# A change to a kernel

A Trainium2 kernel in raw Bass. Each change is traced through the code before it is run; then its result is given, and at the end why.

## The inputs

From the reference program:

~~~python
D_MODEL = 1024
BATCH = 1
SEQ = 512
DEPTH = 2
CHUNK = 64
N_META = 16
D_FF = 2816
N_BRANCH = 3
BRANCH_W = 512
RW_HEADS = 8
RW_HEAD = 64
RW_LORA_W = 64
RW_LORA_A = 64
RW_LORA_G = 128
RW_COLS = 3 * BRANCH_W + RW_LORA_W + RW_LORA_A + RW_LORA_G
RW_GN_EPS = 64e-5
ML_HEADS = 4
ML_HEAD = 128
ML_CONV = 4
ML_CHUNK = 64
ML_COLS = 4 * BRANCH_W + 2 * ML_HEADS
DSA_HEADS = 8
DSA_HEAD = 64
DSA_LATENT = 128
IDX_HEADS = 8
IDX_HEAD = 64
TOPK_MAX = 256
QBLOCK = 128
DSA_COLS = BRANCH_W + DSA_LATENT + IDX_HEADS * IDX_HEAD + IDX_HEAD + IDX_HEADS
GATE_COLS = N_BRANCH * D_MODEL
N_IN = RW_COLS + ML_COLS + DSA_COLS + GATE_COLS
NORM_EPS = 1e-6
kernel_name = "hybrid_rwkv7_mlstm_dsa_macaron_encoder"
_drawn_inputs = setup_inputs
def setup_inputs(seed: int = 0) -> dict:
    key = jax.random.key(seed)
    ks = iter(jax.random.split(key, 32))
    f32 = jnp.float32
    def nrm(shape, scale):
        return jax.random.normal(next(ks), shape, f32) * scale
    return {
        "x": nrm((BATCH, SEQ, D_MODEL), 1.0),
        "meta_tokens": nrm((N_META, D_MODEL), 1.0),
        "norm_gain": 1.0 + nrm((DEPTH, 6, D_MODEL), 0.02),
        "ffn_w_in": nrm((DEPTH, 2, D_MODEL, 2 * D_FF), D_MODEL ** -0.5),
        "ffn_w_out": nrm((DEPTH, 2, D_FF, D_MODEL), D_FF ** -0.5),
        "w_in": nrm((DEPTH, D_MODEL, N_IN), D_MODEL ** -0.5),
        "rw_mu": jax.random.uniform(next(ks), (DEPTH, RW_COLS), f32),
        "rw_w0": jnp.linspace(-6.5, -1.5, BRANCH_W, dtype=f32) + nrm((DEPTH, BRANCH_W), 0.1),
        "rw_w_up": nrm((DEPTH, RW_LORA_W, BRANCH_W), RW_LORA_W ** -0.5),
        "rw_a0": nrm((DEPTH, BRANCH_W), 0.1),
        "rw_a_up": nrm((DEPTH, RW_LORA_A, BRANCH_W), RW_LORA_A ** -0.5),
        "rw_g_up": nrm((DEPTH, RW_LORA_G, BRANCH_W), RW_LORA_G ** -0.5),
        "rw_k_k": 0.85 + nrm((DEPTH, BRANCH_W), 0.02),
        "rw_k_a": 1.0 + nrm((DEPTH, BRANCH_W), 0.02),
        "rw_r_k": nrm((DEPTH, RW_HEADS, RW_HEAD), 0.1),
        "rw_gn_gain": 1.0 + nrm((DEPTH, BRANCH_W), 0.02),
        "rw_gn_bias": nrm((DEPTH, BRANCH_W), 0.02),
        "ml_conv_w": nrm((DEPTH, ML_CONV, 2 * BRANCH_W), ML_CONV ** -0.5),
        "ml_conv_b": nrm((DEPTH, 2 * BRANCH_W), 0.02),
        "ml_i_bias": nrm((DEPTH, ML_HEADS), 0.1),
        "ml_f_bias": jnp.linspace(3.0, 6.0, ML_HEADS, dtype=f32) + nrm((DEPTH, ML_HEADS), 0.1),
        "ml_norm_gain": 1.0 + nrm((DEPTH, BRANCH_W), 0.02),
        "dsa_kv_norm": 1.0 + nrm((DEPTH, DSA_LATENT), 0.02),
        "dsa_w_uk": nrm((DEPTH, DSA_HEADS, DSA_HEAD, DSA_LATENT), DSA_HEAD ** -0.5),
        "dsa_w_uv": nrm((DEPTH, DSA_HEADS, DSA_LATENT, DSA_HEAD), DSA_LATENT ** -0.5),
        "w_branch": nrm((DEPTH, N_BRANCH, BRANCH_W, D_MODEL), BRANCH_W ** -0.5),
        "w_out": nrm((DEPTH, D_MODEL, D_MODEL), D_MODEL ** -0.5),
    }
def setup_inputs(seed=0):
    import zlib
    import numpy as np
    out = dict(_drawn_inputs(seed))
    spreads = {}
    factors = {'rw_k_k': 3.073,
     'rw_gn_gain': 2.938,
     'ml_conv_b': 2.812,
     'ml_i_bias': 64.0,
     'ml_norm_gain': 2.836,
     'dsa_kv_norm': 3.766}
    for name, (base, spread) in spreads.items():
        noise = np.random.default_rng([zlib.crc32(name.encode()), seed]).standard_normal(out[name].shape)
        drawn = base * np.exp(spread * noise) if base else spread * noise
        out[name] = __import__('jax').numpy.asarray(drawn.astype(out[name].dtype))
    for name, factor in factors.items():
        out[name] = (out[name] * factor).astype(out[name].dtype)
    return out
~~~

## The kernel

This version passes the check below. Parts that the changes do not touch are left out, as marked.

~~~python
import math
from contextlib import ExitStack
import numpy as np
import concourse.bass as bass
from concourse import mybir
F32 = mybir.dt.float32
F32R = mybir.dt.float32r
ALU = mybir.AluOpType
ACT = mybir.ActivationFunctionType
AX = mybir.AxisListType.X
ds = bass.ds
P = 128
D_MODEL, SEQ, N_META, DEPTH, D_FF = 1024, 512, 16, 2, 2816
T = SEQ + N_META
H2 = T // 2
KD = D_MODEL // P
# ... lines 17 to 33 left out
G_NORM, G_CONVW, G_CONVB, G_MU, G_W0, G_A0, G_KK, G_KA, G_RK, G_GG, G_GB, G_MLN, G_KVN = (
    0, 48, 80, 88, 102, 106, 110, 114, 118, 122, 126, 130, 134)
G_END = 135
# ... lines 37 to 41 left out
QT = [(0, N_META)] + [(N_META + P * j, P) for j in range(SEQ // P)]
ST_ = [(s, min(P, T - s)) for s in range(0, T, P)]
class Cut:
    def __init__(self, t0):
        self.t0 = t0
# ... lines 47 to 49 left out
    def of(self, ap):
        return ap[:, self.t0:T].rearrange("p (a n) -> p a n", a=self.a)
WHOLE, TOKENS = Cut(0), Cut(N_META)
# ... lines 53 to 66 left out
def build_program(nc, x, meta_tokens, norm_gain, ffn_w_in, ffn_w_out, w_in, rw_mu, rw_w0, rw_w_up,
# ... lines 68 to 71 left out
    with ctx:
# ... lines 73 to 77 left out
        def S(name):
            if name not in named:
                if len(named) == len(signals):
                    signals.append(sem(f"signal{len(signals)}"))
                named[name] = signals[len(named)]
            return named[name]
        def sb(stack, name, shape, dt=F32, side="left"):
            names[name] = names.get(name, 0) + 1
            return stack.enter_context(nc.sbuf_tensor(f"{name}_{names[name]}", shape, dt, side=side))
# ... lines 87 to 91 left out
        ssq = nc.alloc_sbuf_tensor_at("ssq", [P, 3, T], F32, offset=nc.sbuf_base - 3 * T * 4)
# ... lines 93 to 99 left out
        prm = sb(ctx, "prm", [P, G_END])
        rs = sb(ctx, "rs", [P, T])
# ... lines 102 to 104 left out
        act_evac, dve_evac = sem("act_evac"), sem("dve_evac")
# ... lines 106 to 140 left out
        class Params:
# ... lines 142 to 170 left out
            def out(self, v, bank):
                v.wait_ge(S("params_turned"), 1)
                nc.vector.tensor_copy(prm[:], bank[:, 0:G_END]).then_inc(S("params"), 1)
        def phase_start(st):
            xt = sb(st, "xt", [P, 5, D_MODEL])
            firstp = Params(st)
            with nc.Block() as block:
# ... lines 178 to 231 left out
                def _(v):
                    nc.vector.memset(fo[:], 0.0).then_inc(dve_own, 1)
                    nc.vector.memset(ssq[:], 0.0).then_inc(dve_own, 1)
# ... lines 235 to 240 left out
        class Lead:
# ... lines 242 to 248 left out
            def gain(self, k):
# ... lines 250 to 253 left out
            def scalar(self, act, between=None):
# ... lines 255 to 260 left out
                for k in range(KD):
                    act.wait_ge(S("h_new"), k + 1)
                    if self.later:
                        nc.scalar.activation(uh[:, k], h[:, k], ACT.Copy, scale=self.gain(k)).then_inc(S("u_high"), 1)
                    if k >= 2:
                        act.wait_ge(S("h_summed"), k - 1)
                    nc.scalar.activation(self.ring[k % 2], h[:, k], ACT.Square).then_inc(S("squares"), 1)
                    if between and self.later:
                        between(act, k)
                if self.later:
                    act.wait_ge(S("recip"), 2)
                    nc.scalar.activation(rs[:], rs[:], ACT.Sqrt).then_inc(S("rs"), 1)
                else:
                    self.root(act, 1)
                    for k in range(KD):
                        act.wait_ge(S("normed"), k + 1)
                        nc.scalar.activation(uh[:, k], self.ring[k % 4], ACT.Copy).then_inc(S("u_high"), 1)
                        if between:
                            between(act, k)
            def column_sums(self, src, first, last):
                for j, (t0, n) in enumerate(ST_):
                    ins = nc.tensor.matmul(self.sums[0:n, 64 * j:64 * j + 64], src[:, t0:t0 + n], ones[:, 0:64],
                                           start=first and j == 0, stop=last, skip_group_check=True)
                return ins
# ... lines 285 to 294 left out
            def tensor_post(self, pe):
                self.column_sums(ssq[:, 2], True, False)
                self.column_sums(ssq[:, 1], False, True).then_inc(S("summed"), 1)
# ... lines 298 to 300 left out
            def tensor_square(self, pe, k):
                pe.wait_ge(S("squares"), k + 1)
                if not self.later:
                    self.column_sums(self.ring[k % 2], k == 0, k == KD - 1).then_inc(S("h_summed"), 1)
# ... lines 305 to 310 left out
            def factor(self, v, own, x):
# ... lines 312 to 318 left out
            def vector(self, v):
# ... lines 320 to 325 left out
                def low(k):
                    v.wait_ge(S("u_high"), k + 1)
                    nc.vector.scalar_tensor_tensor(out=ul[:, k], in0=h[:, k], scalar=self.gain(k),
                                                   in1=uh[:, k].bitcast(F32), op0=ALU.mult, op1=ALU.subtract
                                                   ).then_inc(S("u_low"), 1)
                for k in range(KD):
                    own(nc.vector.tensor_tensor(fo[:, k], fo[:, k], self.spread, ALU.mult))
                    nc.vector.tensor_tensor(h[:, k], h[:, k], fo[:, k], ALU.add).then_inc(S("h_new"), 1)
# ... lines 334 to 340 left out
                if self.later:
                    own(nc.vector.tensor_scalar(halves(rs[:]), self.wide_sums, 1.0 / D_MODEL, EPS, ALU.mult, ALU.add))
                    v.sem_inc(S("sums_read"), 1)
                    nc.vector.reciprocal(rs[:], rs[:]).then_inc(S("recip"), 1)
# ... lines 345 to 347 left out
                def subtract(k):
# ... lines 349 to 372 left out
        class Out:
# ... lines 374 to 379 left out
            def put(self, act, m, ready):
                cut = self.cut
                ps = PS[:, 2 * (m % 4):2 * (m % 4) + cut.a, 0:cut.n]
                act.wait_ge(self.done, ready)
# ... lines 384 to 387 left out
                nc.scalar.activation(cut.of(ssq[:, m % 2]), ps, ACT.Square).then_inc(S("out_squares"), 1)
                nc.scalar.activation(cut.of(fo[:, m]), ps, ACT.Copy, scale=self.gs[:, m:m + 1]
                                     ).then_inc(S("out_put"), 1)
            def add(self, v):
                for m in range(1, KD - 1):
# ... lines 393 to 398 left out
                    nc.vector.tensor_tensor(ssq[:, 2, t], ssq[:, 2, t] if m > 1 else ssq[:, 0, t], ssq[:, m % 2, t],
                                            ALU.add).then_inc(S("added"), 1)
        def phase_ffn(hh, hl, l, which, pre, gain, cut):
            with ExitStack() as st:
# ... lines 403 to 416 left out
                with nc.Block() as block:
# ... lines 418 to 437 left out
                    def _(g):
                        def low(n, r, nk):
                            g.wait_ge(S("high"), n + 1)
                            g.sem_inc(S("pool_passed"), 1)
                            g.tensor_tensor(WL[:, r, 0:nk], W[:, r, 0:nk], WH[:, r, 0:nk].bitcast(F32), ALU.subtract
                                            ).then_inc(S("split"), 1)
# ... lines 444 to 457 left out
                        def tile(i, s):
                            pe.wait_ge(dve_evac, 4 * i + s + 1)
                            for q in range(2):
                                pe.wait_ge(S("split"), 8 * i + 2 * s + q + 1 + R)
                                for j in range(4):
                                    product(s, (2 * s + q) % R, j, 4 * q + j)
# ... lines 464 to 503 left out
                    def _(act):
                        def high(n, turn, r, nk):
# ... lines 506 to 508 left out
                            nc.scalar.activation(WH[:, r, 0:nk], W[:, r, 0:nk], ACT.Copy).then_inc(S("high"), 1)
                        def silu(i, j):
                            act.wait_ge(S("gate_out"), 2 * i + j + 1)
                            nc.scalar.activation(sg[:, j, cut.t0:T], sg[:, j, cut.t0:T], ACT.Silu).then_inc(act_evac, 1)
# ... lines 513 to 535 left out
                    def _(v):
                        lead.vector(v)
                        v.wait_ge(S("rs"), 1)
                        v.wait_ge(S("unit_done"), 2 * R)
                        with v.Fori(0, NI) as i:
                            for j in range(2):
# ... lines 542 to 552 left out
                                v.wait_ge(act_evac, 2 * i + j + 1)
# ... lines 554 to 559 left out
                                nc.vector.tensor_tensor(part(hl), of_hid, part(hh).bitcast(F32), ALU.subtract
# ... lines 561 to 563 left out
                        out.add(v)
                        if nextp:
                            v.wait_ge(S("gs"), 1)
                            nextp.out(v, PS[:, 0])
            clear()
# ... lines 569 to 581 stand in the diff
            made = lambda s, m: (s - 1) * KD + m - EARLY
            units = [("b", 0, m, 0) for m in range(KD)]
            for s in (1, 2):
                for m in range(KD):
                    if made(s, m) >= 0:
                        units += [("g", s, m, 0), ("g", s, m, 4)]
                    units += [("b", s, m, 0)]
            units += [("o", 0, m, k0) for m in range(KD) for k0 in (0, 4)]
            NU = len(units)
            at_unit = {u: i for i, u in enumerate(units)}
            gate_ps = lambda n: PS[:, 2 * (n % 2):2 * (n % 2) + cut.a, 0:cut.n]
            branch_ps = lambda q: PS[:, 4 + 2 * (q % 2):4 + 2 * (q % 2) + cut.a, 0:cut.n]
            NG = 2 * KD - EARLY
            done = S("unit_done")
            out = Out(st, gain, 1.0, done, cut)
            with nc.Block() as block:
# ... lines 598 to 609 left out
                def _(g):
                    for u in range(R, NU):
                        g.wait_ge(S("high"), u - R + 1)
                        g.tensor_tensor(WL[:, u % R], W[:, u % R], WH[:, u % R].bitcast(F32), ALU.subtract
                                        ).then_inc(S("split"), 1)
                @block.scalar
                def _(act):
                    def high(u):
# ... lines 618 to 635 stand in the diff
                        if u < KD:
                            nc.scalar.activation(gates[:, u, cut.t0:T], gates[:, u, cut.t0:T], ACT.Sigmoid).then_inc(S("first_gate"), 1)
                        elif u < KD + EARLY:
                            x = vg[:, u - KD, cut.t0:T]
                            nc.scalar.activation(x, x, ACT.Sigmoid).then_inc(S("first_gate"), 1)
                        if u < R:
                            continue
# ... lines 643 to 650 stand in the diff
                def _(pe):
                    for u, (kind, s, m, k0) in enumerate(units):
# ... lines 653 to 655 left out
                        if kind == "g":
                            if k0 == 0 and n >= 2:
                                pe.wait_ge(act_evac, n - 1)
                            dst, x, high_, low_, nk = gate_ps(n), k0, uh, ul, KD
# ... lines 660 to 666 stand in the diff
                                    pe.wait_ge(act_evac, NG - 1 + m)
                                elif m < 4:
                                    pe.wait_ge(S("multiplied"), 3 * KD - 3 + m)
                                else:
# ... lines 671 to 678 stand in the diff
                                half = cut.span(a)
                                last = exact(dst[:, a], WH[:, u % R, j], WL[:, u % R, j], high_[:, x + j, half],
                                             low_[:, x + j, half], x + j == 0, x + j == nk - 1)
                        last.then_inc(done, 1)
                    pe.wait_ge(S("out_put"), KD - 3)
                    for _ in range(7):
                        nc.tensor.matmul(PS[:, 0, 0:P], ones[:], ones[:], start=True, stop=True)
                @block.vector
# ... lines 687 to 704 stand in the diff
                            v.wait_ge(done, at_unit["b", s, m, 0] + 1)
                            if n >= 0:
# ... lines 707 to 717 stand in the diff
                    out.add(v)
        def phase_end(st):
# ... lines 720 to 745 left out
        def phase_rwkv(pj, pj_dsa, tok, y_of, l, st):
# ... lines 747 to 774 left out
            RAW = 4
# ... lines 776 to 785 left out
            with nc.Block() as block:
                @block.sync
                def _(sp):
                    for u in range(dense.RING):
                        dense.load(sp, u)
                    for dst, src in ((lora[0:64], rw_w_up), (lora[64:P], rw_a_up), (gup[:], rw_g_up)):
                        sp.dma_start(dst, src[ds(l, 1)].rearrange("a k n -> (a k) n")).then_inc(loaded, 16)
# ... lines 793 to 805 left out
                def _(v):
# ... lines 807 to 812 left out
                    v.wait_ge(S("rs"), 1)
                    def scaled(i):
                        v.wait_ge(S("d_unit"), max(4, dense.per * (i + 1)))
                        t, n = i - nrw, P if i - nrw < 9 else 80
                        if i < nrw:
                            if i >= RAW:
                                v.wait_ge(S("copied"), i - RAW + 1)
                            dst = raw[:, i % RAW]
                        else:
                            dst = pj_dsa[t][0:n]
# ... lines 823 to 844 left out
                    nc.vector.tensor_tensor(s1[:], s2[:], s1[:], ALU.subtract).then_inc(S("logs"), 1)
# ... lines 846 to 884 left out
                def _(act):
                    def sigmoid(i):
                        act.wait_ge(S("lora"), i + 1)
                        m = i % 4
                        dst, c = (s1[:, m], G_W0) if i < 4 else (a_[:, m], G_A0)
                        nc.scalar.activation(halves(dst), slot(i), ACT.Sigmoid, bias=col(c, m)
                                             ).then_inc(S("sigmoid"), 1)
                    def decay(dst, src, scale):
                        nc.scalar.activation(dst, src, ACT.Exp, scale=scale).then_inc(S("decays"), 1)
# ... lines 894 to 898 left out
                    def after(given):
# ... lines 900 to 913 left out
                    nc.scalar.activation(th[0:64], pj[0:64, T_WA], ACT.Tanh).then_inc(S("th"), 1)
# ... lines 915 to 933 left out
                    nc.scalar.activation(s4[:], kh, ACT.Square).then_inc(S("kappa_squares"), 1)
# ... lines 935 to 1029 left out
            with nc.Block() as block:
                @block.vector
                def _(v):
                    own = Chain(v, dve_own)
                    tt = nc.vector.tensor_tensor
                    def add_inputs(p, c):
# ... lines 1036 to 1038 left out
                        tt(state[:], sps, nn[:, c], ALU.add).then_inc(S("state"), 1)
                    nc.vector.memset(state[:], 0.0).then_inc(S("state"), 1)
                    for g in range(NG):
# ... lines 1042 to 1062 left out
                        tt(za[:], zps, zb[:], ALU.add).then_inc(S("powers"), 1)
                        v.wait_ge(S("last_factor"), g + 1)
                        tt(zb[:], zps, za[:], ALU.add).then_inc(S("inverse"), 1)
# ... lines 1066 to 1115 left out
                def _(p):
                    msk = pairmask[:].unsqueeze(1).broadcast_to([P, GC, 4, 64])
                    for g in range(NG):
# ... lines 1119 to 1129 left out
                        if g < KD:
                            if g:
                                p.wait_ge(S("u_low"), g)
                            p.tensor_tensor(normed[:], h[:, g], rs[:], ALU.mult).then_inc(S("u_scaled"), 1)
# ... lines 1134 to 1232 left out
            with nc.Block() as block:
# ... lines 1234 to 1237 left out
                def _(v):
# ... lines 1239 to 1257 left out
                    def gated(m):
                        v.wait_ge(S("joined"), m + 1)
                        v.wait_ge(S("gates"), m + 1)
                        stt(out=halves(y[:, m]), in0=halves(y[:, m]), scalar=col(G_GB, m), in1=pair(G_PAIR[m]),
                            op0=ALU.add, op1=ALU.mult).then_inc(S("gated"), 1)
                    bonus_terms(0)
                    for m in range(4):
                        v.wait_ge(S("sum_y"), m + 1)
                        stt(out=halves(y[:, m]), in0=pair(m), scalar=-1.0 / 64, in1=halves(y[:, m]),
                            op0=ALU.mult, op1=ALU.add).then_inc(S("centred"), 1)
# ... lines 1268 to 1285 left out
                def _(act):
                    for m in range(4):
                        act.wait_ge(S("centred"), m + 1)
                        nc.scalar.activation(s3[:, m], y[:, m], ACT.Square).then_inc(S("y_squares"), 1)
# ... lines 1290 to 1292 left out
                def _(pe):
# ... lines 1294 to 1316 left out
                    def gates(m):
# ... lines 1318 to 1340 left out
        class Dense:
# ... lines 1342 to 1372 left out
            def load(self, sp, u):
# ... lines 1374 to 1376 left out
                if u >= self.units:
                    sp.dma_start(self.W[:, r], self.ahead[u - self.units]).then_inc(landed[r], 16)
# ... lines 1379 to 1383 left out
            def high(self, act, u):
# ... lines 1385 to 1388 left out
                nc.scalar.activation(self.WH[:, r], self.W[:, r], ACT.Copy).then_inc(S("d_high"), 1)
            def low(self, g, u):
                r = u % self.RING
                g.wait_ge(S("d_high"), u + 1)
                g.tensor_tensor(self.WL[:, r], self.W[:, r], self.WH[:, r].bitcast(F32), ALU.subtract
                                ).then_inc(S("d_split"), 1)
# ... lines 1395 to 1429 left out
            def after(self, act, given, whole=True, upto=None):
# ... lines 1431 to 1439 left out
        def phase_dsa(pj, tok, of_ml, y_of, l, st):
# ... lines 1441 to 1476 left out
            with nc.Block() as block:
# ... lines 1478 to 1487 left out
                def _(pe):
# ... lines 1489 to 1510 left out
                    def turn(j, hd):
# ... lines 1512 to 1516 left out
                        for m in list(range(1, j + 1)) + [0]:
# ... lines 1518 to 1520 left out
                            dst = meta(j)[:, 0:n] if m == 0 else PS[0:kn, 4, (m - 1) * P:(m - 1) * P + n]
# ... lines 1522 to 1583 left out
                def _(act):
# ... lines 1585 to 1592 left out
                    def exponentials(j, hd):
                        n, nk = QT[j][1], sum(QT[j])
# ... lines 1595 to 1599 left out
                    def probabilities(j, hd):
                        n, nk = QT[j][1], sum(QT[j])
# ... lines 1602 to 1618 left out
                    def values_out(j, a):
                        t0, n = QT[j]
                        act.wait_ge(S("value_made"), j * H // 2 + a + 1)
                        nc.scalar.activation(y_of[2][:, a, t0:t0 + n], PS[:, 5, 0:n], ACT.Copy).then_inc(S("y"), 1)
                    nc.scalar.activation(sq, ckv, ACT.Square).then_inc(S("ckv_squares"), 1)
                    act.wait_ge(S("ckv_recip"), 1)
                    nc.scalar.activation(rs[:], rs[:], ACT.Sqrt).then_inc(S("ckv_rsqrt"), 1)
# ... lines 1626 to 1663 left out
                def _(v):
                    own = Chain(v, dve_own)
                    assert TOPK == 16 * H
                    def scores(j):
                        n, nk = QT[j][1], sum(QT[j])
# ... lines 1669 to 1680 left out
                    def select(j):
                        n, nk = QT[j][1], sum(QT[j])
# ... lines 1683 to 1686 left out
                    nc.vector.reciprocal(rs[:], rs[:]).then_inc(S("ckv_recip"), 1)
# ... lines 1688 to 1698 left out
                    for j, (t0, n) in enumerate(QT):
                        nk = t0 + n
# ... lines 1701 to 1717 left out
                        for hd in range(H):
# ... lines 1719 to 1725 left out
                            else:
                                own(nc.vector.reciprocal(stat[0:n, q, 3:4], stat[0:n, q, 2:3]))
                                nc.vector.tensor_scalar(lg[0:n, q, 0:nk], lg[0:n, q, 0:nk], stat[0:n, q, 3:4], None,
# ... lines 1729 to 1734 left out
                        if more:
                            nk1 = sum(QT[j + 1])
                            b1 = bias[:, (j + 1) % 2]
# ... lines 1738 to 1751 stand in the diff
            one4 = ones[0:4, 0:1].broadcast_to([4, T])
            ibf = sb(st, "ibf", [4, 2])
            at = sb(st, "at", [P, NS, 4])
            nmb = sb(st, "nmb", [P, H, T])
# ... lines 1756 to 1762 stand in the diff
            put = lambda act, t, ps: nc.scalar.activation(
                cut.of(gates[:, EARLY + t] if t < KD - EARLY else vg[:, t - (KD - EARLY)]), ps, ACT.Copy)
            dense = Dense(st, w_in[ds(l, 1)].rearrange("a (k p) n -> p (a k) n", p=P),
                          [((0, C_GATE + P * (EARLY + t), P),) for t in range(KD)], put, (6, 2, 6, 2, 6, 2, 6, 6), ring=ring, ahead=branch_blocks(l)[0:4], cut=cut)
# ... lines 1767 to 1771 left out
            SHIFT = 512 - P
            out_bank = lambda hd: 4 + 2 * (hd % 2)
            sums = lambda hd: PS[:, out_bank(hd), 64:64 + 4 * NS]
            hsums = lambda hd: PS[:, out_bank(hd), 128:128 + 4 * NS]
            shifted = lambda b: flat(b)[:, SHIFT:SHIFT + T]
# ... lines 1777 to 1782 left out
            with nc.Block() as block:
                @block.sync
                def _(sp):
                    for c, src in enumerate((ml_i_bias, ml_f_bias)):
                        sp.dma_start(ibf[:, c:c + 1], src[ds(l, 1)].rearrange("a h -> h a")).then_inc(loaded, 16)
                    for u in range(dense.all_units):
                        dense.load(sp, u)
                @block.tensor
                def _(pe):
                    def scores(e):
                        hd, i = steps[e]
                        s0, n = ST_[i]
                        if e >= 2:
                            pe.wait_ge(S("weighed"), e - 1)
# ... lines 1797 to 1804 stand in the diff
                        s0, n = ST_[i]
                        pe.wait_ge(S("weighed"), e + 1)
# ... lines 1807 to 1810 left out
                        for j0, j1 in spans(s0):
                            last = nc.tensor.matmul(
                                shifted(out_bank(hd))[:, j0:j1], vt[0:n, i, hd * P:(hd + 1) * P], ss[0:n, e % 2, j0:j1],
                                start=i == 0, stop=i == NS - 1 or j1 == P, skip_group_check=True)
                        last.then_inc(S("summed"), 1)
                    def column_sums(dst, src, hd, name):
                        for j, (t0, n) in enumerate(ST_):
                            last = nc.tensor.matmul(dst[0:n, 4 * j + hd:4 * j + hd + 1], src[:, t0:t0 + n],
                                                    ones[:, 0:1], start=True, stop=True, skip_group_check=True)
                        last.then_inc(S(name), 1)
                    def weight_sums(hd):
                        pe.wait_ge(S("weights"), NS * (hd + 1))
# ... lines 1823 to 1829 stand in the diff
                                             skip_group_check=True)
                    def spread_factor(hd):
                        pe.wait_ge(S("factor"), hd + 1)
# ... lines 1833 to 1901 left out
                def _(g):
                    own = Chain(g, pool_own)
# ... lines 1904 to 1926 stand in the diff
                        for c0, c1, b in ((0, 400, 0), (400, T, 1)):
                            last = nc.vector.tensor_scalar(dst[:, c0:c1], PS[0:4, 2 * g + b, 0:c1 - c0],
# ... lines 1929 to 1935 stand in the diff
                    own(nc.vector.tensor_tensor_scan(bsum, one4, gf[:], 0.0, ALU.mult, ALU.add))
                    own(nc.vector.tensor_tensor(tmp4, gi[:], bsum, ALU.subtract))
                    v.sem_inc(S("a"), 1)
                    own(nc.vector.tensor_tensor_scan(msum[:], tmp4, tmp4, 0.0, ALU.max, ALU.max))
                    own(nc.vector.tensor_tensor(bsum, bsum, msum[:], ALU.add))
# ... lines 1941 to 1946 left out
                        last = nc.vector.tensor_copy(at[0:n, j], PS[0:n, 0, 4 * j:4 * j + 4])
                    own(last)
# ... lines 1949 to 1957 stand in the diff
                        if e >= 3:
                            v.wait_ge(S("weighed"), e - 2)
                        if i == 0:
                            v.wait_ge(S("spread_out"), hd + 1)
                        diagonal = nc.vector.scalar_tensor_tensor(
                            out=dd[0:n, e % 3, s0:s0 + n], in0=nmb[0:n, hd, s0:s0 + n], scalar=at[0:n, i, hd:hd + 1],
                            in1=triangle[0:n, 0:n], op0=ALU.add, op1=ALU.min)
                        if s0 + n == T:
# ... lines 1966 to 1973 left out
                    def read_sums(hd):
                        v.wait_ge(S("weight_sums"), hd + 1)
                        v.wait_ge(S("h_sums"), hd + 1)
# ... lines 1977 to 1991 left out
                    def factor(hd):
                        r = rq[:, hd::4]
                        tt(r, r, den[:, hd::4], ALU.mult).then_inc(S("factor"), 1)
# ... lines 1995 to 2008 left out
                    for e, (hd, i) in enumerate(steps):
                        if e + 2 < len(steps):
                            decay(e + 2)
                        s0, n = ST_[i]
# ... lines 2013 to 2016 left out
                        nc.vector.scalar_tensor_tensor(
                            out=ss[0:n, e % 2, s0:T], in0=shifted(2 * (e % 2))[0:n, s0:T], scalar=P ** -0.5,
                            in1=dd[0:n, e % 3, s0:T], op0=ALU.mult, op1=ALU.mult).then_inc(S("weighed"), 1)
                        if i:
                            v.wait_ge(S("weighed"), e + 1)
                            v.wait_ge(S("weights"), e)
                            tt(weights[0:n, s0:T], weights[0:n, s0:T], ss[0:n, e % 2, s0:T], ALU.add
                               ).then_inc(S("weights"), 1)
# ... lines 2025 to 2036 left out
                    factor(H - 1)
# ... lines 2038 to 2040 left out
                def _(act):
                    own = Chain(act, act_own)
                    def v_out(j):
                        n = ST_[j][1]
                        act.wait_ge(S("v_turned"), j + 1)
# ... lines 2046 to 2053 stand in the diff
                    v_out(2)
                    v_out(3)
                    v_out(4)
# ... lines 2057 to 2061 left out
                    dense.after(act, 4)
                    nc.scalar.activation(pj[:, MO:MO + 4], pj[:, MO:MO + 4], ACT.Sigmoid).then_inc(S("o_gate"), 1)
# ... lines 2064 to 2068 left out
                    for hd in range(H):
                        act.wait_ge(S("spread"), hd + 1)
                        nc.scalar.activation(halves(nmb[:, hd]), pair(SPREAD[hd]), ACT.Copy).then_inc(S("spread_out"), 1)
                    dense.after(act, 20)
                    dense.after(act, 24)
                    for m in range(8):
                        dense.after(act, 24 + 4 * m)
                        silu(m)
                    dense.after(act, sum(START))
                    def sums_out(hd):
# ... lines 2079 to 2085 stand in the diff
                        nc.scalar.activation(r, r, ACT.Sqrt).then_inc(S("h_rsqrt"), 1)
                    for e, (hd, i) in enumerate(steps):
                        s0, n = ST_[i]
                        act.wait_ge(S("decay_log"), e + 1)
                        nc.scalar.activation(dd[0:n, e % 3, s0:T], dd[0:n, e % 3, s0:T], ACT.Exp
                                             ).then_inc(S("decay"), 1)
                        if i == 1:
                            if hd:
                                act.wait_ge(S("weight_sums"), hd)
                            act.wait_ge(S("weighed"), e)
                            nc.scalar.activation(weights[:], ss[:, (e - 1) % 2], ACT.Copy).then_inc(S("weights"), 1)
                            if hd:
# ... lines 2098 to 2103 stand in the diff
                    sums_out(H - 1)
                    root(H - 1, H, H)
        def run(phase, *args):
# ... lines 2107 to 2110 left out
        for l in range(DEPTH):
            after = WHOLE if l + 1 < DEPTH else TOKENS
# ... lines 2113 to 2118 left out
            with ExitStack() as outer:
                y_dsa = sb(outer, "y_dsa", [P, 4, T])
                y_of = (fo[:, 0:4], fo[:, 4:8], y_dsa[:])
                tok = sb(outer, "tok", [P, 5, 16], side="right")
                gates = sb(outer, "gates", [P, KD, T])
                with ExitStack() as late:
                    with ExitStack() as front:
                        kv = sb(front, "kv_dsa", [P, 2, T])
                        pj_dsa = ([gates[:, t] for t in range(4)] + [kv[:, 0]] + [gates[:, 4 + t] for t in range(4)] +
                                  [kv[:, 1]])
                        with ExitStack() as st:
                            pj = sb(st, "pj_rw", [P, 14, T])
                            phase_rwkv(pj, pj_dsa, tok, y_of, l, st)
# ... lines 2132 to 2146 stand in the diff
                    debug(nc, "y_dsa", y_dsa, l)
# ... lines 2148 to 2154 stand in the diff
        run(phase_end)
_INS = ["x", "meta_tokens", "norm_gain", "ffn_w_in", "ffn_w_out", "w_in", "rw_mu", "rw_w0", "rw_w_up", "rw_a0",
        "rw_a_up", "rw_g_up", "rw_k_k", "rw_k_a", "rw_r_k", "rw_gn_gain", "rw_gn_bias", "ml_conv_w", "ml_conv_b",
# ... lines 2158 to 2171 left out
~~~

## The check

Each version is built for the chip and then run in the instruction-level simulator with its race detector on. The run must end, and the outputs must be finite and agree with the reference within bounds. A version can fail by a data race, a semaphore race, a deadlock, NaN or inf, wrong values, a read of memory that it has not written, or a refusal by the build. The simulator fills memory that was never written with NaN and refuses most reads of bytes that still belong to an earlier tile.

## Change 1, to the kernel above

~~~diff
--- before.py
+++ after.py
@@ -569,13 +569,16 @@
         def branch_blocks(l):
             wb = w_branch[ds(l, 1)].rearrange("a g (k p) n -> p (a g k) n", p=P)
             return [wb[:, 0:4, m * P:(m + 1) * P] for m in range(KD)]
-        def phase_merge(gates, vg, y_of, mh, ml, ring, l, gain, cut, st):
+        def phase_merge(gates, vg, y0, y_of, mh, ml, ring, l, gain, cut, st):
             R = 4
             W, WH, WL = ring
             yh = sb(st, "y_high", [P, 4, T], F32R)
             yl = sb(st, "y_low", [P, 4, T], F32R)
             part = sb(st, "part", [P, 2, T])
-            gt = sb(st, "gt", [P, 4, T])
+            gt = sb(st, "gt", [P, 2, T])
+            gate_at = (gt[:, 0], gt[:, 1], ssq[:, 1], ssq[:, 2])
+            high_of = (y0[0], yh, y0[0])
+            low_of = (y0[1], yl, y0[1])
             wv = w_in[ds(l, 1)].rearrange("a (k p) n -> p (a k) n", p=P)
             wo = w_out[ds(l, 1)].rearrange("a (k p) n -> p (a k) n", p=P)
             wb = w_branch[ds(l, 1)].rearrange("a g (k p) n -> p (a g k) n", p=P)
@@ -618,18 +621,17 @@
                         act.wait_ge(landed[u % R], 16 * (u // R))
                         act.wait_ge(done, u - R + 1)
                         nc.scalar.activation(WH[:, u % R], W[:, u % R], ACT.Copy).then_inc(S("high"), 1)
-                    def y_high(s):
-                        if s:
-                            act.wait_ge(done, at_unit["b", s - 1, KD - 1, 0] + 1)
-                        for k in range(4):
-                            nc.scalar.activation(yh[:, k, cut.t0:T], y_of[s][:, k, cut.t0:T], ACT.Copy).then_inc(S("y_high"), 1)
+                    def y_high(s, k):
+                        if s == 2:
+                            act.wait_ge(done, at_unit["b", 0, KD - 1, 0] + 1)
+                        nc.scalar.activation(high_of[s][:, k, cut.t0:T], y_of[s][:, k, cut.t0:T], ACT.Copy
+                                             ).then_inc(S("y_high"), 1)
                     def gate(s, m):
                         n = made(s, m)
                         act.wait_ge(done, at_unit["g", s, m, 4] + 1)
                         if n >= 4:
                             act.wait_ge(S("multiplied"), s * KD + m - 3)
-                        nc.scalar.activation(cut.of(gt[:, n % 4]), gate_ps(n), ACT.Sigmoid).then_inc(act_evac, 1)
-                    y_high(0)
+                        nc.scalar.activation(cut.of(gate_at[n % 4]), gate_ps(n), ACT.Sigmoid).then_inc(act_evac, 1)
                     for u in range(NU + R):
                         if R <= u < NU:
                             high(u)
@@ -643,8 +645,8 @@
                         kind, s, m, k0 = units[u - R]
                         if kind == "g" and k0:
                             gate(s, m)
-                        if kind == "b" and m == KD - 1 and s < 2:
-                            y_high(s + 1)
+                        if kind == "b" and s < 2 and m < 4:
+                            y_high(s + 1, m)
                         if kind == "o" and k0:
                             out.put(act, m, u - R + 1)
                 @block.tensor
@@ -660,7 +662,7 @@
                         elif kind == "b":
                             if q >= 2:
                                 pe.wait_ge(S("multiplied"), q - 1)
-                            dst, x, high_, low_, nk = branch_ps(q), 0, yh, yl, 4
+                            dst, x, high_, low_, nk = branch_ps(q), 0, high_of[s], low_of[s], 4
                         else:
                             if k0 == 0:
                                 if m < 2:
@@ -671,8 +673,8 @@
                                     pe.wait_ge(S("out_put"), m - 3)
                             dst, x, high_, low_, nk = PS[:, 2 * (m % 4):2 * (m % 4) + cut.a, 0:cut.n], k0, mh, ml, KD
                         for j in range(4):
-                            if kind == "b" and m == 0:
-                                pe.wait_ge(S("y_low"), 4 * s + j + 1)
+                            if kind == "b" and s and m == 0:
+                                pe.wait_ge(S("y_low"), 4 * (s - 1) + j + 1)
                             if kind == "o" and m == 0:
                                 pe.wait_ge(S("mixture"), k0 + j + 1)
                             for a in range(cut.a):
@@ -687,18 +689,18 @@
                 def _(v):
                     own = Chain(v, dve_own)
                     tt = nc.vector.tensor_tensor
-                    def y_low(s):
-                        for k in range(4):
-                            v.wait_ge(S("y_high"), 4 * s + k + 1)
-                            tt(yl[:, k, cut.t0:T], y_of[s][:, k, cut.t0:T], yh[:, k, cut.t0:T].bitcast(F32), ALU.subtract).then_inc(S("y_low"), 1)
-                    y_low(0)
+                    def y_low(s, k):
+                        v.wait_ge(S("y_high"), 4 * (s - 1) + k + 1)
+                        tt(low_of[s][:, k, cut.t0:T], y_of[s][:, k, cut.t0:T], high_of[s][:, k, cut.t0:T].bitcast(F32),
+                           ALU.subtract).then_inc(S("y_low"), 1)
                     out.gains(v)
                     for m in range(KD):
                         v.wait_ge(done, at_unit["b", 0, m, 0] + 1)
                         v.wait_ge(S("first_gate"), m + 1)
                         tt(cut.of(gates[:, m]), branch_ps(m), cut.of(gates[:, m]), ALU.mult).then_inc(S("multiplied"), 1)
+                        if 1 <= m < 5:
+                            y_low(1, m - 1)
                     for s in (1, 2):
-                        y_low(s)
                         for m in range(KD):
                             n, q = made(s, m), s * KD + m
                             x = gates[:, m, cut.t0:T]
@@ -707,11 +709,13 @@
                                 v.wait_ge(act_evac, n + 1)
                             else:
                                 v.wait_ge(S("first_gate"), KD + m + 1)
-                            factor = gt[:, n % 4] if n >= 0 else vg[:, m]
+                            factor = gate_at[n % 4] if n >= 0 else vg[:, m]
                             tt(cut.of(part[:, q % 2]), branch_ps(q), cut.of(factor), ALU.mult
                                ).then_inc(S("multiplied"), 1)
                             v.wait_ge(S("multiplied"), q + 1)
                             own(tt(x, x, part[:, q % 2, cut.t0:T], ALU.add))
+                            if s == 1 and 1 <= m < 5:
+                                y_low(2, m - 1)
                             if s == 2:
                                 own(nc.vector.tensor_copy(mh[:, m, cut.t0:T], x))
                                 tt(ml[:, m, cut.t0:T], x, mh[:, m, cut.t0:T].bitcast(F32), ALU.subtract).then_inc(S("mixture"), 1)
@@ -1738,14 +1742,14 @@
                             own(nc.vector.tensor_scalar(b1[:, 0:nk1], score[:, 0:nk1], TAKEN, NEG,
                                                         ALU.not_equal, ALU.mult))
                             own(nc.vector.memset(b1[0:64, nk1 - 64:nk1], NEG))
-        def phase_mlstm(pj, vg, tok, gates, y_of, ring, l, cut, st):
+        def phase_mlstm(pj, vg, tok, gates, y_of, y0, ring, l, cut, st):
             H = 4
-            MQ, MK, MO = 0, 4, 8
+            MO = 8
             NS = len(ST_)
-            cv = sb(st, "cv", [P, 8, T])
+            cv0 = sb(st, "cv0", [P, T])
             vt = sb(st, "vt", [P, NS, BW])
             msum = sb(st, "msum", [4, T])
-            weights = sb(st, "weights", [P, T])
+            weights = rs[:]
             triangle = sb(st, "triangle", [P, P])
             dd = sb(st, "dd", [P, 3, T])
             gi, gf = weights[0:4], dd[0:4, 2]
@@ -1756,7 +1760,9 @@
             ss = sb(st, "ss", [P, 2, T])
             tmp4, bsum = nmb[0:4, H - 1], ss[0:4, 1]
             den, floor = (sb(st, n, [P, 4 * len(ST_)]) for n in ("den", "floor"))
-            hq = cv[:, MQ:MQ + 4]
+            tile = lambda m: m // 2 + 4 * (m % 2)
+            convolved = lambda m: pj[:, m - 1] if m else cv0[:]
+            hq = lambda hd: convolved(2 * hd)
             rq = sb(st, "ml_rq", [P, 4 * len(ST_)])
             flat = lambda b: PS[:, b:b + 2].rearrange("p a n -> p (a n)")
             hy = y_of[1]
@@ -1797,8 +1803,8 @@
                         if i == 0:
                             pe.wait_ge(S("silu"), 2 * hd + 2)
                         for j0, j1 in spans(s0):
-                            last = nc.tensor.matmul(shifted(2 * (e % 2))[0:n, j0:j1], cv[:, MK + hd, s0:s0 + n],
-                                                    cv[:, MQ + hd, j0:j1], start=True, stop=True)
+                            last = nc.tensor.matmul(shifted(2 * (e % 2))[0:n, j0:j1], convolved(2 * hd + 1)[:, s0:s0 + n],
+                                                    convolved(2 * hd)[:, j0:j1], start=True, stop=True)
                         last.then_inc(S("scores"), 1)
                     def values(e):
                         hd, i = steps[e]
@@ -1823,7 +1829,7 @@
                         column_sums(sums(hd), weights, hd, "weight_sums")
                     def square_sums(hd):
                         pe.wait_ge(S("h_squares"), hd + 1)
-                        column_sums(hsums(hd), hq[:, hd], hd, "h_sums")
+                        column_sums(hsums(hd), hq(hd), hd, "h_sums")
                     def occupy(bank, count):
                         for _ in range(count):
                             nc.tensor.matmul(PS[:, bank, 2 * P:3 * P], ones[:], ones[:], start=True, stop=True,
@@ -1904,23 +1910,30 @@
                     own(g.memset(triangle[:], 0.0))
                     g.affine_select(out=triangle[:], in_=triangle[:], compare_op=ALU.is_ge, fill=NEG, base=0,
                                     pattern=[[1, P]], channel_multiplier=-1).then_inc(S("triangle"), 1)
-                    for u in range(dense.all_units):
+                    for u in range(dense.units):
+                        dense.low(g, u)
+                    for k in range(4):
+                        g.wait_ge(S("y_high"), k + 1)
+                        g.tensor_tensor(y0[1][:, k, cut.t0:T], y_of[0][:, k, cut.t0:T],
+                                        y0[0][:, k, cut.t0:T].bitcast(F32), ALU.subtract)
+                    for u in range(dense.units, dense.all_units):
                         dense.low(g, u)
                 @block.vector
                 def _(v):
                     own = Chain(v, dve_own)
                     tt = nc.vector.tensor_tensor
                     def convolve(m):
+                        w, dst = tile(m), convolved(m)
                         own(nc.vector.tensor_scalar(
-                            cv[:, m], pj[:, m], prm[:, G_CONVW + 24 + m:G_CONVW + 25 + m],
-                            prm[:, G_CONVB + m:G_CONVB + m + 1], ALU.mult, ALU.add))
+                            dst, pj[:, m], prm[:, G_CONVW + 24 + w:G_CONVW + 25 + w],
+                            prm[:, G_CONVB + w:G_CONVB + w + 1], ALU.mult, ALU.add))
                         for back in (1, 2, 3):
-                            c = G_CONVW + 8 * (3 - back) + m
+                            c = G_CONVW + 8 * (3 - back) + w
                             own(nc.vector.scalar_tensor_tensor(
-                                out=cv[:, m, back:T], in0=pj[:, m, 0:T - back], scalar=prm[:, c:c + 1],
-                                in1=cv[:, m, back:T], op0=ALU.mult, op1=ALU.add))
+                                out=dst[:, back:T], in0=pj[:, m, 0:T - back], scalar=prm[:, c:c + 1],
+                                in1=dst[:, back:T], op0=ALU.mult, op1=ALU.add))
                         v.sem_inc(S("convolved"), 1)
-                    convolve(MQ)
+                    convolve(0)
                     v.wait_ge(loaded, 32)
                     v.wait_ge(S("gates_turned"), 1)
                     for g, dst in ((1, gf), (0, gi)):
@@ -1929,7 +1942,7 @@
                                                            ibf[:, g:g + 1], None, ALU.add)
                         own(last)
                         v.sem_inc(S("gates_in"), 1)
-                    convolve(MK)
+                    convolve(1)
                     v.wait_ge(S("softplus"), 1)
                     own(nc.vector.tensor_scalar(gf[:], gf[:], 0.0, None, ALU.min))
                     own(nc.vector.tensor_tensor(gf[:], gf[:], msum[:], ALU.subtract))
@@ -1949,9 +1962,8 @@
                     v.sem_inc(S("a_out"), 1)
                     for t in (den, floor, rq):
                         own(nc.vector.memset(t[:], 1.0))
-                    for hd in range(1, H):
-                        convolve(MQ + hd)
-                        convolve(MK + hd)
+                    for m in range(2, 2 * H):
+                        convolve(m)
                     def decay(e):
                         hd, i = steps[e]
                         s0, n = ST_[i]
@@ -2046,8 +2058,7 @@
                         nc.scalar.activation(vt[0:n, j], PS[0:n, 4 + j % 2, :], ACT.Copy).then_inc(S("v_out"), 1)
                     def silu(m):
                         act.wait_ge(S("convolved"), m + 1)
-                        at_ = (MQ, MK)[m % 2] + m // 2
-                        nc.scalar.activation(cv[:, at_], cv[:, at_], ACT.Silu).then_inc(S("silu"), 1)
+                        nc.scalar.activation(convolved(m), convolved(m), ACT.Silu).then_inc(S("silu"), 1)
                     v_out(0)
                     v_out(1)
                     dense.after(act, 0)
@@ -2079,7 +2090,7 @@
                         act.wait_ge(S("summed"), NS * (hd + 1))
                         nc.scalar.activation(hy[:, hd], shifted(out_bank(hd)), ACT.Copy).then_inc(S("sums_out"), 1)
                         act.wait_ge(S("sums_out"), hd + 1)
-                        nc.scalar.activation(hq[:, hd], hy[:, hd], ACT.Square).then_inc(S("h_squares"), 1)
+                        nc.scalar.activation(hq(hd), hy[:, hd], ACT.Square).then_inc(S("h_squares"), 1)
                     def root(first, last, count):
                         act.wait_ge(S("h_recip"), count)
                         r = rq[:].rearrange("p (j h) -> p j h", h=H)[:, :, first:last]
@@ -2098,6 +2109,9 @@
                                 sums_out(hd - 1)
                         if e:
                             dense.after(act, given[e - 1], upto=dense.units)
+                        if hd == 2 and i < 4:
+                            nc.scalar.activation(y0[0][:, i, cut.t0:T], y_of[0][:, i, cut.t0:T], ACT.Copy
+                                                 ).then_inc(S("y_high"), 1)
                     root(0, H - 1, H - 1)
                     dense.after(act, KD * dense.tiles)
                     act.wait_ge(S("weight_sums"), H)
@@ -2132,15 +2146,17 @@
                             clear()
                         vg = sb(outer, "vg", [P, EARLY, T], side="right")
                         pj_ml = sb(late, "pj_ml", [P, 12, T], side="right")
-                        of_ml = ([pj_ml[:, t] for t in range(8)] + [vg[:, t] for t in range(4)] +
+                        of_ml = ([pj_ml[:, 2 * t] for t in range(4)] + [pj_ml[:, 2 * t + 1] for t in range(4)] +
+                                 [vg[:, t] for t in range(4)] +
                                  [pj_ml[:, 8 + t] for t in range(4)])
                         with ExitStack() as st:
                             phase_dsa(pj_dsa, tok, of_ml, y_of, l, st)
                         clear()
                     ring = tuple(sb(outer, n, [P, 4, 4, P], dt)
                                  for n, dt in (("W", F32), ("W_high", F32R), ("W_low", F32R)))
+                    y0 = tuple(sb(outer, n, [P, 4, T], F32R) for n in ("y0_high", "y0_low"))
                     with ExitStack() as st:
-                        phase_mlstm(pj_ml, vg, tok, gates, y_of, ring, l, after, st)
+                        phase_mlstm(pj_ml, vg, tok, gates, y_of, y0, ring, l, after, st)
                     clear()
                 if debug is not None:
                     debug(nc, "fo", fo, l)
@@ -2148,7 +2164,7 @@
                 mh = sb(outer, "mixed_high", [P, KD, T], F32R)
                 ml = sb(outer, "mixed_low", [P, KD, T], F32R)
                 with ExitStack() as st:
-                    phase_merge(gates, vg, y_of, mh, ml, ring, l, G_NORM + 3 * KD, after, st)
+                    phase_merge(gates, vg, y0, y_of, mh, ml, ring, l, G_NORM + 3 * KD, after, st)
                 clear()
             ffn(1, G_NORM + 5 * KD, after)
         run(phase_post_norm)
~~~

### Trace

1. Hunks in diff order.
 - `phase_merge` takes `y0`. `gt` shrinks from 4 to 2 tiles. `gate_at` adds `ssq[:, 1]` and `ssq[:, 2]`. `high_of`/`low_of` choose `y0` for s=0 and s=2, and `yh`/`yl` for s=1.
 - ACT: `y_high(s, k)` runs one tile at a time, and `y_high(0)` is gone. Gates write `gate_at[n % 4]`.
 - PE: operands come from `high_of[s]`, and the `y_low` wait applies only for s>0.
 - DVE: `y_low(s, k)` is interleaved, and the factor comes from `gate_at`.
 - `phase_mlstm`: `cv` (8 tiles) becomes `cv0` plus `pj[:, m-1]`, `weights` becomes `rs[:]`, and `hq` becomes a function. ACT writes `y0[0]`, and Pool writes `y0[1]`.
 - Driver: `of_ml` interleaves q and k tiles, and `y0` is allocated on `outer`.

2. Layout of q and k. `of_ml` puts q tile t at `pj_ml[:, 2t]`, k tile t at `2t+1`, v in `vg`, and o at 8..11. `tile(m)` gives 0,4,1,5,2,6,3,7, so `pj[:, 0]` takes the weights of q0, `pj[:, 1]` those of k0 (channel tile 4), and `pj[:, 7]` those of k3. The columns `G_CONVW + 24 + w` and `G_CONVB + w` follow the same index. `MO = 8` still names the o tiles.

3. Does the shifted convolution overwrite a live tile? `convolve(0)` reads `pj[:, 0]` and writes `cv0`. `convolve(1)` reads `pj[:, 1]` and writes `pj[:, 0]`, whose last reader is the last `own(...)` of `convolve(0)`. `convolve(4)` reads `pj[:, 4]` and writes `pj[:, 3]`, the input of `convolve(3)`. `convolve(7)` writes `pj[:, 6]`. Input and output never share a tile. ACT's `silu(m)` waits `convolved >= m + 1` and touches `convolved(m)`, that is `pj[:, m-1]`, while DVE next reads `pj[:, m+1]` and writes `pj[:, m]`. The accesses are disjoint.

4. Matmul readers. `scores` for head 2 uses `convolved(5)` = `pj[:, 4]` (k2) as stationary operand and `convolved(4)` = `pj[:, 3]` (q2) as moving operand, after `silu >= 6`. `hq(2)` is again `pj[:, 3]`. ACT squares into it after `summed >= 15`, and matmuls complete in program order as the Trainium skill's TensorE page says, so the head's score reads are over. Head 3 reads `pj[:, 5]` and `pj[:, 6]`, which are other tiles.

5. Is `rs` live in mLSTM? The dsa phase already overwrote it (`reciprocal(rs[:], rs[:])`, then `Sqrt`), so the earlier norm factor was spent. The mLSTM `put` is a plain Copy with no `rs`. The later `Lead` writes `rs` through `tensor_scalar(halves(rs[:]), ...)` before its root. `gi = weights[0:4]` works on an AP, and the size is [P, T] in both versions. Omitted lines could still name `rs`, `hq[...]` or `cv`; no printed line does.

6. `y0` production. On ACT at hd == 2, i = 0..3, tile i of `y_of[0]` = `fo[:, i]` is copied. mLSTM writes `hy = y_of[1]` = `fo[:, 4:8]`, so the source is stable. Pool waits `y_high >= k + 1` and subtracts. Both operands are in SBUF, and the F32R output has the form that `WL` has. Could Pool block a needed unit? It first does `range(dense.units)`, all weights this phase consumes. Only the four ahead units follow, and inside the step loop ACT issues none of their highs, because of `upto=dense.units`. ACT reaches hd == 2 without needing those lows. No cycle appears.

7. The Pool subtractions carry no increment. Their first foreign reader is PE in the merge block. Between them lie later Pool work, the end of the block and `clear()`, which stand between all phases. The helper body is omitted. Within mLSTM nobody reads `y0[1]`. Only `cut.t0:T` is written, and merge gets the same `after`, reading through `cut.span(a)`, so no unwritten column is met.

8. Merge, s=0: PE reads `y0` with no wait, written in the previous phase. In ACT iteration u=4, `high(4)` needs done >= 1, then unit 0 gives `y_high(1, 0)`. At u=7, `high(7)` needs done >= 4, then comes `y_high(1, 3)`. DVE after m=1 waits y_high >= 1, and after m=4 waits y_high >= 4, which is `y_high(1, 3)`. PE unit 8 (b,1,0) waits `y_low >= 1..4`. DVE reaches these after unit 4, so there is no loop back to unit 8.

9. Merge, s=1. With EARLY 4 (from the split of `put` between `gates` and `vg`), units 8..11 are b,1,0..3, units 12 and 13 are the gate for m=4, and unit 14 is b,1,4. `y_high(2, 0)` comes at u=12 and waits done >= 8, after PE's last read of `y0` for s=0. DVE waits y_high >= 5 before `y_low(2, 0)`, which carries that ordering to the overwrite of `y0[1]`. The last, `y_high(2, 3)` at u=15, follows `high(15)` needing done >= 12. Unit 11 (q=11) needs multiplied >= 10, and DVE gets past q=9 with only `y_high(2, 0)` behind it. DVE's `y_low(2, 3)` follows m=4 and needs y_high >= 8, issued at u=15, before `gate(1, 4)` at u=17. PE for b,2,0 waits `y_low >= 5..8`. The counts match: 8 of each.

10. Is `y_high` mixed across phases? mLSTM raises it 4 times and merge counts from 0. `clear()` stands after mLSTM, and `S` names are given anew per phase. In each phase only ACT raises it, so no increments can be mistaken for each other.

11. `ssq` as gate buffers. NG = 12. Gate n=2 goes to `ssq[:, 1]` and n=3 to `ssq[:, 2]`. Reuse for n=4 (s=2, m=0) waits multiplied >= 16+0-3 = 13, which covers q=12, the reader of n=0. The last gates, n=10 and n=11, land in `ssq[:, 1]` and `ssq[:, 2]`. Can `out.put` write `ssq[:, 1]` while DVE still reads a gate? `put(0)` runs at k0=4 after the done of (o,0,4), which waited `mixture >= 8`. The eighth mixture follows DVE's read of gate 11, after `own(...)`. `put(1)` is later still. `add` writes `ssq[:, 2]` on DVE after that. The earlier contents of `ssq` were consumed by the rwkv phase's lead, and merge's `Out` rewrites all three. With the `TOKENS` cut the gate and `put` writes leave columns 0..15 untouched.

12. Space, T*4 = 2112 bytes. mLSTM: `cv` loses 7 tiles and `weights` 1, so 16896 less. `y0` adds 8 tiles, 16896 more, net zero. Merge: mixed 33792 + yh/yl 16896 + part 4224 + gt 4224 = 59136 plus small gains. mLSTM over the same outer set: pj_ml 25344 + cv0 2112 + vt 10240 + msum 2112 + triangle 512 + dd 6336 + nmb 8448 + ss 4224 = 59328, plus about 330 bytes of small tiles. Merge therefore stays about level with a phase whose size did not change. `pj_ml` is released before `mh` is allocated.

13. No fault stands in the printed lines. The riskiest new access is the gates in `ssq` beside `Out.put`, closed by `pe.wait_ge(S("mixture"), k0 + j + 1)`. Next is the unsignalled Pool write of `y0[1]`, which rests on the phase boundary. Forecast: the version should pass, with residual risk in omitted lines.

Verdict before the run: it passes the check (chance of passing: 86 in 100).

### Result

The version failed with a data race.

~~~text
RaceCondition: Single-core race (core 0)
READ(u_low_1) without proper synchronization with prior op WRITE(ssq_49) which is Activation instruction #808, but this READ is only synchronized with Activation instructions through #806.
Prior Instruction I-13332 : ACT Activation wait:S[signal0]>=20 out=[dt.float32@ssq_49_set+528:[[1584, 128], [1, 528]]] in=[dt.float32@PS_set:[[4096, 128], [512, 2], [1, 264]], 0, 1, 0] func=ActivationFunctionType.Sigmoid  update:S[act_evac]++1
Current Instruction I-14091 :  PE Matmult out=[dt.float32@PS_set+1024:[[4096, 128], [1, 264]]] in=[dt.float32r@u_low_1_set+3168:[[4224, 128], [1, 264]], dt.float32r@W_high_2_set+1280:[[2048, 128], [1, 128]]] start_tensor_calc=False stop_tensor_calc=False tile_size=(128, 128) tile_position=(0, 0) 
~~~

## Trying a fix

The message pairs ACT's `Sigmoid` write at `ssq_49` +528, tile 1, with PE's read of `u_low_1` at +3168, tile 6 of rows of 8*528. The two names therefore share bytes: `ssq` is placed by `offset=nc.sbuf_base - 3 * T * 4`, and the offsets fit tiles 5..7 of `ul`. ACT's wait for 20 is for unit 19, `("g", 1, 6, 4)`, n=2. PE's `W_high_2` offset 1280 is slot 2, j=2, and bank 2 fits unit 22, `("g", 1, 7, 4)`, n=3. Every gate unit still multiplies `ul`, so the new `gate_at` destroys tile 6, and n=3 would destroy tile 7; a wait alone cannot help. A repair needs two tiles dead until `out.put`. Merge no longer reads `y_of[0]`, which is `fo[:, 0:4]`, so `fo[:, 2]` and `fo[:, 3]` serve both slots without more space.

~~~diff
--- before.py
+++ after.py
@@ -577,5 +577,5 @@
             part = sb(st, "part", [P, 2, T])
             gt = sb(st, "gt", [P, 2, T])
-            gate_at = (gt[:, 0], gt[:, 1], ssq[:, 1], ssq[:, 2])
+            gate_at = (gt[:, 0], gt[:, 1], fo[:, 2], fo[:, 3])
             high_of = (y0[0], yh, y0[0])
             low_of = (y0[1], yl, y0[1])
~~~

The gates no longer touch `ul`. `put(2)` and `put(3)` write these `fo` tiles only after PE has waited for all eight mixtures, hence after DVE's last gate reads, and `y_of[1]` uses `fo[:, 4:8]`. The new risk is Pool's unsignalled read of `y_of[0]` in mLSTM, which rests on the phase boundary; PE's early reads of `y0[1]` already passed across it. Space is unchanged. A left-out use of `fo`, or a later fault in the second layer, remains possible. Chance of passing: 88 in 100.

The patched version passed the check.

The run confirms that the build, the race detector and the values accept gates in `fo[:, 2]` and `fo[:, 3]`; the patched version was not run on a chip. The patch cures the fault and keeps the two-tile `gt`, with no added wait. "A repair needs two tiles dead until `out.put`" is too strict: a slot need only be free until DVE has read its last gate.

## Why change 1 failed

The rule is in the allocation line and the printed reads: `ul` stays live until the last "g" unit, and `ssq`, placed by an explicit offset, has no bytes of its own. The line that allocates `ul` is left out; that the shared bytes are its last three tiles is inferred from the message's names and offsets. Before the change, merge wrote `ssq` in `put` and `add`, at the "o" units, behind every "g" unit in PE order. A chip would be harmed too, since the overwrite is in the program itself (not run).

The trace in hindsight. Step 11 went wrong. It said "The earlier contents of `ssq` were consumed by the rwkv phase's lead", treating `ssq` as storage of its own. Beyond the reuse of a slot by a later gate, it compared the new gates only with `out.put` and `out.add`, and step 13 named the gates in `ssq` beside `Out.put` as the riskiest access. Step 13's "No fault stands in the printed lines" fell with it: the allocation line and the reads of `ul` by the "g" units are both printed.

The trace never quoted the allocation line. Its offset, `nc.sbuf_base - 3 * T * 4`, points below the current base, at space already handed out, which calls for asking whose bytes those are and when they die.

The part of step 11 that orders the last gate reads before `put` through the eighth mixture holds. The patched version rests on it, because `put(2)` and `put(3)` write the same `fo` tiles.

To carry over. When a change writes an existing buffer at a new point in the program, read its allocation: one placed at an explicit offset may overlay another tensor, so check the new write also against every read and write of that tensor that is not ordered before it.
